# A change to a kernel

A Trainium2 kernel in raw Bass. Each change is traced through the code before it is run; then its result is given, and at the end why.

## The inputs

From the reference program:

~~~python
D_MODEL = 1024
BATCH = 1
SEQ = 256
DEPTH = 2
GLA_HEADS = 4
GLA_VW = D_MODEL // 2
GLA_DV = GLA_VW // GLA_HEADS
GLA_KW = GLA_VW // 2
GLA_DK = GLA_KW // GLA_HEADS
GLA_LORA = 16
GLA_TAU = 16.0
GLA_CHUNK = 64
RWKV_W = D_MODEL - GLA_VW
RWKV_HEAD = 64
RWKV_HEADS = RWKV_W // RWKV_HEAD
RWKV_W_LORA = 32
RWKV_A_LORA = 32
RWKV_G_LORA = 96
RWKV_LNX_EPS = 64e-5
ATT_HEADS = 8
ATT_HEAD = D_MODEL // ATT_HEADS
IDX_HEADS = 8
IDX_DIM = 64
TOPK_MAX = 256
Q_BLOCK = 128
ROPE_THETA = 10000.0
NEG = -1e30
PEER_HEADS = 8
PEER_DKEY = 128
PEER_NKEYS = 128
PEER_N_EXPERTS = PEER_NKEYS * PEER_NKEYS
PEER_TOPK = 16
PEER_TOKEN_BLOCK = 128
DN_ALPHA = (2 * DEPTH) ** 0.25
DN_BETA = (8 * DEPTH) ** -0.25
LN_EPS = 1e-5
N_EVEN = (DEPTH + 1) // 2
N_ODD = DEPTH // 2
GLA_SPLITS = (GLA_KW, GLA_KW, GLA_VW, GLA_VW, GLA_LORA)
RWKV_SPLITS = (RWKV_W, RWKV_W, RWKV_W, RWKV_W_LORA, RWKV_A_LORA, RWKV_G_LORA)
GLA_IN = sum(GLA_SPLITS)
RWKV_IN = sum(RWKV_SPLITS)
F32 = jnp.float32
def setup_inputs(seed=0):
    out = dict(first_inputs(seed))
    for name, value in second_inputs(seed + 1).items():
        if name != "x":
            out[name + "_2"] = value
    return out
def setup_inputs(seed=0):
    import zlib
    import numpy as np
    out = dict(_drawn_inputs(seed))
    spreads = {}
    factors = {'gla_a_b': 3.246,
     'rwkv_w2': 8.0,
     'rwkv_lnx_b': 2.705,
     'norm_mix_g_2': 3.392,
     'conv_b_2': 11.827,
     'conv_ln_g_2': 18.013,
     'conv_ln_b_2': 16.28,
     'hgrn_onorm_g_2': 8.0,
     'norm_xa_g_2': 8.0,
     'norm_mem_g_2': 7.655,
     'router_group_b_2': 64.0,
     'router_expert_b_2': 43.904,
     'final_norm_g_2': 7.858,
     'norm_ffn_g_2': 8.0,
     'router_group_w_2': 3.857,
     'router_expert_w_2': 3.713,
     'moe_w_gate_2': 3.492,
     'moe_w_up_2': 3.306,
     'moe_w_down_2': 3.3}
    for name, (base, spread) in spreads.items():
        noise = np.random.default_rng([zlib.crc32(name.encode()), seed]).standard_normal(out[name].shape)
        drawn = base * np.exp(spread * noise) if base else spread * noise
        out[name] = jnp.asarray(drawn.astype(out[name].dtype))
    for name, factor in factors.items():
        out[name] = (out[name] * factor).astype(out[name].dtype)
    return out
~~~

## The kernel

This version passes the check below. Parts that the changes do not touch are left out, as marked.

~~~python
from contextlib import ExitStack
import numpy as np
import concourse.bass as bass
from concourse import mybir
ALU = mybir.AluOpType
ACT = mybir.ActivationFunctionType
AXX = mybir.AxisListType.X
F32 = mybir.dt.float32
U32 = mybir.dt.uint32
I32 = mybir.dt.int32
F32R = mybir.dt.float32r
BF16 = mybir.dt.bfloat16
P = 128
T = 256
TT = T // P
D = 1024
KD = D // P
# ... lines 18 to 28 left out
NKEYS = 128
# ... lines 30 to 33 left out
NSLOT = 4
JC = 2
TG = 32
JG = 8
PEER_SLOTS = NKEYS // JC
# ... lines 39 to 73 left out
NCONST = _at
# ... lines 75 to 79 left out
SEQ = {}
_n = 0
for _i, _name in enumerate(FIX):
    SEQ[_name] = _n
# ... lines 84 to 115 left out
def two_blocks(nc, x, mem, consts, cols, rows, small, subk, wfix, peer, moe, gtab, ctab, kvtab, out):
# ... lines 117 to 119 left out
    xtok = nc.alloc_sbuf_tensor("xtok", [P, TT, D], F32)
    xT_at = -(-nc.sbuf_base // 32) * 32
    xT = nc.alloc_sbuf_tensor("xT", [P, KD, T], F32)
    xT_r = nc.alloc_sbuf_tensor_at("xT_rounded", [P, KD * T], F32R, offset=xT_at)
    con = nc.alloc_sbuf_tensor("con", [P, NCONST], F32)
# ... lines 125 to 134 left out
    ps = nc.alloc_psum_tensor("ps", [P, 8, 512], F32)
# ... lines 136 to 160 left out
    def bank(b, *shape):
        v = ps[:, b, :]
        n = 1
        for d in shape:
            n *= d
        v = v[:, 0:n] if shape else v
        if len(shape) == 2:
            return v.rearrange("p (a b) -> p a b", a=shape[0])
        if len(shape) == 3:
            return v.rearrange("p (a b c) -> p a b c", a=shape[0], b=shape[1])
        return v
# ... lines 172 to 180 left out
    def S(name):
        if name not in sems:
            sems[name] = nc.alloc_semaphore(name)
        return sems[name]
    full = [S(f"slot{s}_loaded") for s in range(NSLOT)]
# ... lines 186 to 207 left out
    def chunk_wait(pe, n):
        pe.wait_ge(full[n % NSLOT], 16 * (n // NSLOT + 1))
# ... lines 210 to 234 left out
        for tt in range(TT):
# ... lines 236 to 240 left out
    def take_transposed(dve, dst, use, gain=None):
        for tt in range(TT):
# ... lines 243 to 252 left out
    def pe_turn_tile(pe, src, use, tt):
        pe.wait_ge(S("z_ready"), TILE_Z[use] + tt + 1)
        for q in range(2):
            for k in range(4):
                c = (4 * q + k) * P
                last = pe.transpose(ps[:, 2 * tt + q, k * P:(k + 1) * P], src[:, tt, c:c + P], ident)
            last.then_inc(S("tile_turned"), 1)
    def pe_tile_taken(pe, use, tt):
        pe.wait_ge(S("tile_by_dve"), TILE_DVE[use] + tt + 1)
        pe.wait_ge(S("tile_by_act"), TILE_ACT[use] + tt + 1)
    def dve_take_tile(dve, use, tt):
        gain, bias = TILE_GAIN[use]
        if bias:
            dve.wait_ge(S("norm_cols_in"), 1)
        dve.wait_ge(S("tile_turned"), TILE_PE[use] + 2 * tt + 1)
        for k in range(4):
            dst, src = xT[:, k, tt * P:(tt + 1) * P], ps[:, 2 * tt, k * P:(k + 1) * P]
            if bias:
                last = dve.tensor_scalar(dst, src, col(gain, k), col(bias, k), ALU.mult, ALU.add)
            else:
                last = dve.tensor_scalar(dst, src, col(gain, k), None, ALU.mult)
        last.then_inc(S("tile_by_dve"), 1)
    def act_take_tile(act, use, tt):
        gain, bias = TILE_GAIN[use]
        if bias:
            act.wait_ge(S("norm_cols_in"), 1)
        act.wait_ge(S("tile_turned"), TILE_PE[use] + 2 * tt + 2)
        for k in range(4, 8):
            dst, src = xT[:, k, tt * P:(tt + 1) * P], ps[:, 2 * tt + 1, (k - 4) * P:(k - 3) * P]
            if bias:
                last = act.activation(dst, src, ACT.Identity, bias=col(bias, k), scale=col(gain, k))
            else:
                last = act.activation(dst, src, ACT.Copy, scale=col(gain, k))
        last.then_inc(S("tile_by_act"), 1)
# ... lines 287 to 303 left out
    def dve_rows_gained(dve, use, rows_in):
        dve.wait_ge(S("tile_turned"), TILE_PE[use] + 4)
        dve.wait_ge(S("lnrow_in"), rows_in)
        link(dve.tensor_tensor(xtok[:, :, :], xtok[:, :, :], over(lnrow[:, 0, :], 1, TT), ALU.mult))
        link(dve.tensor_tensor(xtok[:, :, :], xtok[:, :, :], over(lnrow[:, 1, :], 1, TT), ALU.add))
        dve.sem_inc(S("x_ready"), 1)
    def pe_channels(pe, w, c0, n, rhs, b, o, kd=KD):
# ... lines 311 to 316 stand in the diff
                             start=(k == 0), stop=(k == kd - 1))
        return last
    def slot(name, cols_, kd=KD):
        return ring[:, SEQ[name] % NSLOT, 0:kd * cols_].rearrange("p (k n) -> p k n", k=kd)
# ... lines 321 to 394 left out
    catT = A(12048, KD, T)
# ... lines 396 to 406 stand in the diff
    def even_clear(pool):
# ... lines 408 to 416 left out
                       rows[0:1, o:o + 2 * D].to_broadcast([P, 2 * D])).then_inc(S("lnrow_in"), 16)
# ... lines 418 to 427 stand in the diff
        pe.transpose(ps[:, 7, 0:n], lnrow[0:n, 0, 0:P], ident[0:n, 0:n]).then_inc(S("norm_rows_turned"), 1)
# ... lines 429 to 437 left out
        def pair_of_tiles(name):
            chunk_wait(pe, SEQ[name])
            for h in range(2):
                b = turn()
                for i in range(2):
                    last = pe_channels(pe, slot(name, 512), (2 * h + i) * P, P, xT, b, i * T)
                last.then_inc(mm, 1)
        def two_token_tiles(name):
            chunk_wait(pe, SEQ[name])
            for tt in range(TT):
                pe_tokens(pe, slot(name, 512), 0, 512, xT, tt, turn()).then_inc(mm, 1)
        pair_of_tiles("gqk")
        chunk_wait(pe, SEQ["gsm"])
        w = slot("gsm", 176)
        b = turn()
        pe_channels(pe, w, 0, 16, xT, b, 0)
        pe_channels(pe, w, 16, 32, xT, b, T).then_inc(mm, 1)
        b = turn()
# ... lines 456 to 462 stand in the diff
        last.then_inc(S("gz_mm"), 1)
# ... lines 464 to 467 left out
        for tt in range(TT):
# ... lines 469 to 472 left out
        for h2 in range(2):
            for i in range(2):
                for tt in range(TT):
                    q = slice(64 * h2, 64 * h2 + 64)
# ... lines 477 to 490 left out
        for tt in range(TT):
# ... lines 492 to 514 left out
        for tt in range(TT):
# ... lines 516 to 519 left out
        for tt in range(TT):
# ... lines 521 to 533 left out
        for tt in range(TT):
# ... lines 535 to 649 left out
        for tt in range(TT):
# ... lines 651 to 685 left out
        for tt in range(TT):
            pe.wait_ge(S("cat_ready"), tt + 1)
            for k in range(4):
                last = pe.transpose(ps[:, tt, k * P:(k + 1) * P], cat[:, tt, 512 + k * P:512 + (k + 1) * P], ident)
# ... lines 690 to 695 stand in the diff
    def even_scalar(act):
# ... lines 697 to 744 left out
        for tt in range(TT):
# ... lines 746 to 797 left out
        for tt in range(TT):
            act.wait_ge(S("tile_turned"), tt + 1)
            act.copy(catT[:, 0:4, tt * P:(tt + 1) * P], bank(6 + tt, 4, P)).then_inc(S("tile_by_act"), 1)
        for tt in range(TT):
            std_on_scalar(act, f"lnx.{tt}", lst[:, 1, 8 * tt:8 * tt + 8])
            act.wait_ge(S("tile_turned"), 3 + tt)
# ... lines 804 to 815 stand in the diff
# ... lines 816 to 818 left out
        for i in range(2):
            for c in range(NC64):
                q = slice(c * C64, (c + 1) * C64)
# ... lines 822 to 869 left out
        for tt in range(TT):
# ... lines 871 to 1044 left out
        for tt in range(TT):
# ... lines 1046 to 1061 left out
        for tt in range(TT):
            dve.wait_ge(S("eo_mm"), tt + 1)
            for h in range(2):
                xs = xtok[:, tt, 512 * h:512 * h + 512]
                last = dve.scalar_tensor_tensor(xs, xs, ALPHA, bank(4 + 2 * h + tt), ALU.mult, ALU.add)
# ... lines 1067 to 1073 stand in the diff
    cand = A(4096, TT, 8, 256)
    qTp = A(8192, 8, T)
# ... lines 1076 to 1101 left out
    def memory_turned(pe):
        pe.wait_ge(S("mem_normed"), 1)
        pe.wait_ge(S("h_gelu"), PEER_SLOTS)
        for tt in range(TT):
# ... lines 1106 to 1110 left out
    def memory_group(pe, g):
        name, h = ("xk0", "xk1", "xv0", "xv1")[g // 2], g % 2
        b = 5 if g == 7 else 4 + g % 4
        if h == 0:
            chunk_wait(pe, SEQ[name])
# ... lines 1116 to 1124 left out
        for tt in range(TT):
# ... lines 1126 to 1146 left out
        for tt in range(TT):
# ... lines 1148 to 1153 left out
        for tt in range(TT):
            last = dve.tensor_scalar(memtok[:, tt, :], memtok[:, tt, :], rsm_m[:, tt:tt + 1], None, ALU.mult)
        last.then_inc(S("mem_normed"), 1)
    def load_memory(pool):
        pool.wait_ge(S("h_mm"), JC * PEER_SLOTS)
        pool.dma_start(memtok, mem.rearrange("(a p) d -> p a d", p=P)).then_inc(S("mem_in"), 16)
    lnst2, lnst5 = A(23680, TT, 16), A(23648, TT, 16)
    xn1 = A(0, TT, D)
    GROUPS = T // 8
    SHARE = TG // 8
    BLOCK = JG // JC
    NB = 4
# ... lines 1166 to 1186 left out
    def u_raw(c, j):
        return half_slot(c % 4)[:, j * D:(j + 1) * D].rearrange("p (k e) -> p k e", k=KD)
# ... lines 1189 to 1206 stand in the diff
            for c in range(2):
                q = slice(64 * c, 64 * c + 64)
                for h4 in range(2):
                    for h in range(4):
                        last = pe.matmul(ps[:, 4 * tt + 2 * c + h4, h * P:(h + 1) * P],
                                         qTp[q, 4 * h4 + h, tt * P:(tt + 1) * P], skT[q, 4 * h4 + h, :],
                                         start=True, stop=True)
                    last.then_inc(S("psc_mm"), 1)
        hb, gb = PEER_SLOTS * l, GROUPS * l
        def experts_h(c):
            if c >= 2:
                pe.wait_ge(S("h_gelu"), hb + c - 1)
            for j in range(JC):
                m = JC * (hb + c) + j
                pe.wait_ge(S("w1_lo"), m + 1)
                for k in range(KD):
# ... lines 1223 to 1244 left out
        def tile_y(c, j, tt):
            m = JC * (hb + c) + j
            q = slice(tt * P, (tt + 1) * P)
            for h in range(2):
                d = slice(512 * h, 512 * h + 512)
                last = three_passes(pe, bank(4 + 2 * tt + h), (coef_hi[c % 2][:, j, q], coef_lo[c % 2][:, j, q]),
                                    (v_hi[m % NB][:, d], v_lo[m % NB][:, d]),
                                    c == 0 and j == 0, c == PEER_SLOTS - 1 and j == JC - 1)
            return last
        def experts_y(c):
            pe.wait_ge(S("coef"), hb + c + 1)
            for j in range(JC):
                m = JC * (hb + c) + j
                pe.wait_ge(S("w2_lo"), m + 1)
                for tt in range(TT):
# ... lines 1260 to 1271 stand in the diff
        for c in range(PEER_SLOTS):
            experts_h(c)
            if c == SLOTS_AT:
                turn_slots()
# ... lines 1276 to 1282 stand in the diff
        last_experts_y()
    def peer_scalar(act, l):
        hb, gb = PEER_SLOTS * l, GROUPS * l
        def round_x():
            act.wait_ge(S("tile_by_dve"), TILE_DVE[f"xtp{l}"] + 2)
            act.wait_ge(S("tile_by_act"), TILE_ACT[f"xtp{l}"] + 2)
            act.copy(xT_hi, xT[:, :, :]).then_inc(S("x_hi"), 1)
        round_x()
        for g in range(4):
            act.wait_ge(S("pq_mm"), 4 * l + g + 1)
            act.copy(qTp[:, 2 * g:2 * g + 2, :], bank(4 + g, 2, T)).then_inc(S("pq_ev"), 1)
        for b in range(8):
            tt, c, h4 = b // 4, b // 2 % 2, b % 2
            act.wait_ge(S("psc_mm"), 8 * l + b + 1)
            act.copy(s_sb[:, tt, 8 * c + 4 * h4:8 * c + 4 * h4 + 4, :], bank(b, 4, P)).then_inc(S("psc_ev"), 1)
        def split_u(c, j):
            m = JC * (hb + c) + j
            if j == 0:
                act.wait_ge(*u_loaded(l, c))
            if c >= 2:
                act.wait_ge(S("h_mm"), m - NB + 1)
            act.copy(u_hi[m % NB], u_raw(c, j)).then_inc(S("w1_hi"), 1)
        def gelu(c):
            q = c // BLOCK
            act.wait_ge(S("h_mm"), JC * (hb + c + 1))
            if c % BLOCK == 0 and q >= 2:
                act.wait_ge(h_stored[q % 2], 16 * (8 * l + q // 2))
            at = c % BLOCK * JC
            act.activation(h_out[q % 2][:, at:at + JC, :], bank(c % 2, JC, T), ACT.Gelu).then_inc(S("h_gelu"), 1)
            if c % BLOCK == BLOCK - 1:
                act.wait_ge(S("h_gelu"), hb + c + 1)
# ... lines 1314 to 1326 left out
        def split_v(c, j):
            m = JC * (hb + c) + j
            if j == 0:
                act.wait_ge(*v_loaded(l, c))
# ... lines 1331 to 1344 stand in the diff
            for j in range(JC):
                split_u(c, j)
        for c in range(PEER_SLOTS):
            if c + 2 < PEER_SLOTS:
                split_u(c + 2, 0)
            if c == PEER_SLOTS - 1:
# ... lines 1351 to 1354 left out
            if c + 2 < PEER_SLOTS:
# ... lines 1356 to 1361 left out
        for c in range(1, PEER_SLOTS):
# ... lines 1363 to 1369 left out
        for tt in range(TT):
            std_on_scalar(act, f"lnf{l}.{tt}", lnst2[:, tt, 14:15])
            if l == 0:
# ... lines 1373 to 1378 stand in the diff
        def split_x():
            dve.wait_ge(S("x_hi"), l + 1)
            dve.wait_ge(S("tile_by_act"), TILE_ACT[f"xtp{l}"] + 2)
            if l == 1:
                dve.wait_ge(S("kv_stored"), 32)
            dve.tensor_tensor(xT_lo, xT[:, :, :], xT_hi.bitcast(F32), ALU.subtract).then_inc(S("x_split"), 1)
        def residue_u():
            nonlocal done
            for j in range(JC):
                m = JC * (hb + done) + j
                dve.wait_ge(S("w1_hi"), m + 1)
                dve.tensor_tensor(u_lo[m % NB], u_raw(done, j), u_hi[m % NB].bitcast(F32), ALU.subtract)\
# ... lines 1391 to 1415 left out
        for tt in range(TT):
# ... lines 1417 to 1422 left out
        for tt in range(TT):
# ... lines 1424 to 1490 left out
        def residue_v(c, j):
            m = JC * (hb + c) + j
            dve.wait_ge(S("w2_hi"), m + 1)
            dve.tensor_tensor(v_lo[m % NB], v_raw(c, j), v_hi[m % NB].bitcast(F32), ALU.subtract).then_inc(S("w2_lo"), 1)
        def residue_coef(c):
            at = c % BLOCK * JC
            dve.wait_ge(S("coef_hi"), hb + c + 1)
            dve.tensor_tensor(coef_lo[c % 2], h_in[c // BLOCK % 2][:, at:at + JC, :], coef_hi[c % 2].bitcast(F32),
                              ALU.subtract).then_inc(S("coef"), 1)
        for c in range(PEER_SLOTS):
# ... lines 1501 to 1508 left out
        for tt in range(TT):
            dve.wait_ge(S("y_tile"), TT * l + tt + 1)
            for h in range(2):
# ... lines 1512 to 1517 stand in the diff
                dve_take_tile(dve, "xto", tt)
            else:
                dve.wait_ge(S("lnrow_in"), 64)
                link(dve.tensor_tensor(xtok[:, tt, :], xtok[:, tt, :], lnrow[:, 0, :], ALU.mult))
                link(dve.tensor_tensor(xtok[:, tt, :], xtok[:, tt, :], lnrow[:, 1, :], ALU.add))
                link(dve_tile_rms(dve, f"n1.{tt}", xtok[:, tt, :], lnst5[:, tt, :], xn1[:, tt, :]))
                dve.sem_inc(S("z_ready"), 1)
# ... lines 1525 to 1530 stand in the diff
        def load_u(c):
            if c >= 4:
                sp.wait_ge(S("w1_lo"), JC * (hb + c - 3))
            elif c % 2 == 0:
                last = before_peer[l]
                name, count = used[at_seq[last - (last - (3, 0)[c // 2]) % NSLOT]]
                sp.wait_ge(S(name), count)
            sp.dma_start(half_slot(c % 4), peer[hb + c, :, 0:2048]).then_inc(half_full[c % 4], 16)
        def load_v(c):
            if c >= 8:
                sp.wait_ge(S("w2_lo"), JC * (hb + c - 7))
            elif c < 4:
                sp.wait_ge(S("w1_lo"), JC * (hb + PEER_SLOTS - 4 + c + 1))
            elif c < 6:
                for q in range(2):
                    sp.wait_ge(h_stored[q], 16 * (8 * l + 8))
            else:
                sp.wait_ge(S("h_mm"), JC * (hb + PEER_SLOTS))
            sp.dma_start(half_slot(c % 8), peer[hb + c, :, 2048:4096]).then_inc(half_full[c % 8], 16)
        def load_block(b):
            q = b % 2
            if b >= 2:
                sp.wait_ge(S("coef"), hb + BLOCK * (b - 1))
            else:
                for n in range(2):
                    sp.wait_ge(g_stored[n], 16 * (4 * l + 4))
            sp.wait_ge(h_stored[q], 16 * (8 * l + b // 2 + 1))
# ... lines 1558 to 1576 left out
        for tt in range(TT):
# ... lines 1578 to 1593 left out
    def odd_tensor(pe):
        def into(n, tt):
            name, w = (("oqi", 512), ("okv", 328), ("oq0", 512), ("oq1", 512))[n]
            chunk_wait(pe, SEQ[name])
# ... lines 1598 to 1610 left out
        for tt in range(TT):
# ... lines 1612 to 1621 left out
        for tt in range(TT):
# ... lines 1623 to 1639 left out
        def turn_weights(tt):
            pe.wait_ge(S("odd_vector"), ODD_DVE["op"] + 4 * tt)
            for st in range(tt + 1):
                for h in range(8):
                    last = pe.transpose(ps[:, 2 * st + h // 4, (h % 4) * P:(h % 4 + 1) * P],
                                        logit[:, h, st * P:(st + 1) * P], ident)
            last.then_inc(S("odd_tensor"), 1)
        def attend(tt):
            pe.wait_ge(S("odd_vector"), ODD_DVE["opt_ev"] + 4 * tt)
            for h4 in range(2):
                b = (2, 3)[h4] if tt == 0 else h4
                for st in range(tt + 1):
                    last = pe.matmul(ps[:, b, :], kv_raw[:, st, P:2 * P], pT[:, st, h4 * 512:(h4 + 1) * 512],
                                     start=(st == 0), stop=(st == tt))
            last.then_inc(S("odd_tensor"), 1)
# ... lines 1655 to 1660 stand in the diff
        logits(0)
# ... lines 1662 to 1674 left out
    def odd_scalar(act):
# ... lines 1676 to 1681 left out
        for tt in range(TT):
# ... lines 1683 to 1694 left out
        weights(1)
# ... lines 1696 to 1702 stand in the diff
            a = rotA[:, 0:2 * n * half].rearrange("p (h e) -> p h e", e=half)
# ... lines 1704 to 1713 left out
        for tt in range(TT):
# ... lines 1715 to 1726 left out
        for tt in range(TT):
# ... lines 1728 to 1751 left out
        for tt in range(TT):
# ... lines 1753 to 1766 left out
            for st in range(tt + 1):
                for h4 in range(2):
                    last = dve.tensor_copy(pT[:, st, h4 * 512:(h4 + 1) * 512], bank(2 * st + h4))
# ... lines 1770 to 1775 left out
        for tt in range(TT):
            dve.wait_ge(S("oo_tile"), tt + 1)
            for h in range(2):
                xs = xtok[:, tt, 512 * h:512 * h + 512]
                last = dve.scalar_tensor_tensor(xs, xs, ALPHA, bank(4 + 2 * h + tt), ALU.mult, ALU.add)
# ... lines 1781 to 1787 stand in the diff
    gc, gr = A(0, TT, D), A(2048, TT, D)
# ... lines 1789 to 1810 left out
    mT = A(8312, KD, T)
    IN2 = ["w2f", "w2q", "w2a", "w2g", "w2i", "w2gr", "w2gc0", "w2gc1", "w2gq0", "w2gq1"]
# ... lines 1813 to 1816 left out
    def load_second(pool):
        pool.wait_ge(S("cat_ready"), 1)
# ... lines 1819 to 1829 stand in the diff
            if g >= 4:
                pe.wait_ge(S("in2_ev"), g - 3)
            if name in ("w2f", "w2q", "w2a", "w2g"):
                for i in range(2):
                    last = pe_channels(pe, slot(name, 512), (2 * h + i) * P, P, xT, g % 4, i * T)
            else:
                last = pe_tokens(pe, slot(name, 512), 0, 512, xT, h, g % 4)
            last.then_inc(S("in2_mm"), 1)
# ... lines 1838 to 1844 left out
        def turn_heads(src):
# ... lines 1846 to 1848 left out
            last.then_inc(st, 1)
        def turn_rows(src, b):
# ... lines 1851 to 1853 left out
            last.then_inc(st, 1)
        def earlier_blocks():
# ... lines 1856 to 1864 left out
            last.then_inc(st, 1)
        def state(c):
            q, tt = slice(C32 * (c % 4), C32 * (c % 4) + C32), c // 4
# ... lines 1868 to 1871 left out
            last.then_inc(st, 1)
        def output(tt):
            pe.wait_ge(S("second_vector"), M2_DVE["s2" if tt == 0 else "s6"])
            for h in range(4):
                last = pe.matmul(ps[:, 6 + tt, h * P:(h + 1) * P], ATm[:, h, tt, :], iv[:, tt, h * P:(h + 1) * P],
                                 start=True, stop=False, skip_group_check=True)
                for c in range(4 * tt, 4 * tt + 4):
                    if c > 0:
                        q = C32 * (c % 4)
# ... lines 1881 to 1888 stand in the diff
# ... lines 1889 to 1891 left out
        projection(8)
        earlier_blocks()
        projection(9)
        projection(10)
# ... lines 1896 to 1898 left out
        projection(11)
        state(2)
        state(3)
        projection(12)
        state(4)
        state(5)
        projection(13)
# ... lines 1906 to 1920 left out
        def branch(name, lhs, tt, b):
            chunk_wait(pe, SEQ[name])
# ... lines 1923 to 1925 left out
        def turn_merged(tt):
            pe.wait_ge(S("second_vector"), M2_DVE[f"m{tt}"])
            for k in range(KD):
                last = pe.transpose(ps[:, 2 * tt + k // 4, k % 4 * P:(k % 4 + 1) * P], gc[:, tt, k * P:(k + 1) * P], ident)
            last.then_inc(st, 1)
# ... lines 1931 to 1936 left out
        branch("ho", ohT, 0, 2).then_inc(st, 1)
        branch("co", ucT, 1, 4)
        turn_merged(0)
        branch("ho", ohT, 1, 6).then_inc(st, 1)
        for tt in range(TT):
# ... lines 1942 to 1955 stand in the diff
# ... lines 1956 to 1958 left out
        def projected(g):
            name, h = IN2[g // 2], g % 2
            dst, fn = dsts[name]
            act.wait_ge(S("in2_mm"), g + 1)
            if name in ("w2f", "w2q", "w2a", "w2g"):
# ... lines 1964 to 1973 left out
        def output_rows(tt):
            act.wait_ge(S("second_tensor"), M2_PE[f"o{tt}"])
# ... lines 1976 to 2004 left out
        act.wait_ge(S("second_tensor"), M2_PE["kd_t"])
# ... lines 2006 to 2013 left out
        act.wait_ge(S("second_tensor"), M2_PE["ct"])
# ... lines 2015 to 2024 left out
        act.wait_ge(S("second_tensor"), M2_PE["uc"])
        act.copy(ucT[:, :, P:T], bank(5, 4, P)).then_inc(sc, 1)
        projected(19)
        act.wait_ge(S("second_tensor"), M2_PE["oh"])
        act.copy(ohT[:, :, P:T], bank(7, 4, P)).then_inc(sc, 1)
        for tt in range(TT):
            act.wait_ge(S("second_tensor"), M2_PE[f"mt{tt}"])
# ... lines 2032 to 2040 stand in the diff
# ... lines 2041 to 2048 left out
        dve.wait_ge(S("tile_turned"), TILE_PE["xt1"] + 4)
# ... lines 2050 to 2107 left out
        def state_steps(*steps):
            for c in steps:
                dve.wait_ge(S("second_tensor"), M2_PE[f"st{c}"])
# ... lines 2111 to 2127 left out
        dve.wait_ge(S("second_tensor"), M2_PE["off"])
# ... lines 2129 to 2154 left out
        dve.wait_ge(S("second_tensor"), M2_PE["uc"])
        dve.tensor_copy(ucT[:, :, 0:P], bank(4, 4, P)).then_inc(sv, 1)
        dve.tensor_tensor(o_h, o_h, gsil, ALU.mult).then_inc(sv, 1)
        dve.wait_ge(S("second_tensor"), M2_PE["oh"])
        dve.tensor_copy(ohT[:, :, 0:P], bank(6, 4, P)).then_inc(sv, 1)
        for tt in range(TT):
            dve.wait_ge(S("second_tensor"), M2_PE[f"y{tt}"])
# ... lines 2162 to 2167 left out
            dve.wait_ge(S("second_tensor"), M2_PE[f"mt{tt}"])
            dve.tensor_copy(mT[:, 0:4, tt * P:(tt + 1) * P], bank(2 * tt, 4, P)).then_inc(sv, 1)
        for tt in range(TT):
# ... lines 2171 to 2176 stand in the diff
        for h in range(2):
            xs = xtok[:, tt, 512 * h:512 * h + 512]
            last = dve.tensor_tensor(xs, xs, bank(banks[h]), ALU.add)
        link(last)
    kxT, vx, qxT = A(4096, KD, T), A(6144, TT, D), A(8192, KD, T)
    sx, pxT, oxT = A(10240, 8, T), A(12288, 4, TT, T), A(14336, KD, T)
    lnst7 = A(18456, TT, 16)
    hx, hy = A(18440, 8), A(18448, 8)
    def load_memory_kv(pool):
        pool.wait_ge(S("kv_stored"), 32)
        pool.wait_ge(S("x_ready"), 5)
# ... lines 2188 to 2203 stand in the diff
                for e in range(2):
                    last = pe.matmul(ps[:, h, tt * T:(tt + 1) * T], qxT[:, 2 * h + e, tt * P:(tt + 1) * P],
                                     kxT[:, 2 * h + e, :], start=(e == 0), stop=(e == 1))
            last.then_inc(S("xs_ready"), 1)
        def turn_weights(h):
            pe.wait_ge(S("xp"), h + 1)
            for st in range(TT):
                for tt in range(TT):
                    last = pe.transpose(ps[:, 4 + h, st * T + tt * P:st * T + (tt + 1) * P],
                                        sx[:, 2 * h + tt, st * P:(st + 1) * P], ident)
            last.then_inc(S("xp_turned"), 1)
        def values(h):
            pe.wait_ge(S("xp_taken"), h + 1)
            for e in range(2):
                for st in range(TT):
# ... lines 2219 to 2226 stand in the diff
        logits(1)
        turn_weights(0)
        query(3)
# ... lines 2230 to 2236 left out
        turn_weights(3)
# ... lines 2238 to 2243 stand in the diff
                    if tt == 0 and h == 0 and k % 2 == 0:
                        pe.wait_ge(S("xo_in"), k // 2 + 1)
                    last = pe.matmul(bank(4 + 2 * h + tt), oxT[:, k, tt * P:(tt + 1) * P], w[:, k, :],
# ... lines 2247 to 2254 stand in the diff
        def exponentials(h):
            act.wait_ge(S("xs"), h + 1)
            for tt in range(TT):
                last = act.activation(sx[:, 2 * h + tt, :], ps[:, h, tt * T:(tt + 1) * T], ACT.Exp,
                                      bias=hx[:, 2 * h + tt:2 * h + tt + 1], scale=256 ** -0.5)
            last.then_inc(S("xexp"), 1)
        def take_weights(h):
            act.wait_ge(S("xp_turned"), h + 1)
            act.copy(pxT[:, h, :, :], bank(4 + h, 2, T)).then_inc(S("xp_taken"), 1)
        take_query(0)
        take_query(1)
        exponentials(0)
        take_query(2)
# ... lines 2268 to 2273 left out
        take_weights(2)
# ... lines 2275 to 2283 stand in the diff
            link(dve.tensor_reduce(m, bank(h, 2, T), AXX, ALU.max))
# ... lines 2285 to 2305 left out
        for tt in range(TT):
# ... lines 2307 to 2312 stand in the diff
    COLS_S = 2 * T + WINDOW
    NUNIT = 6
    w_hi, w_lo = ([AR(2048 * n + 1024 * m, 1024) for n in range(NUNIT)] for m in range(2))
    xs_hi, xs_lo = (AR(12288 + 8 * COLS_S * m, 8 * COLS_S).rearrange("p (k c) -> p k c", k=KD) for m in range(2))
# ... lines 2317 to 2325 left out
    both = A(R_AT + 392, TT, 32)
    cnt, upto, before, over_, nth = (A(R_AT + 456 + 32 * n, 32) for n in range(5))
# ... lines 2328 to 2357 left out
    def moe_full(kind, b):
        n = SEQ["moe"] + CHUNK_NO[kind, b]
        return full[n % NSLOT], 16 * (n // NSLOT + 1)
    def unit_raw(m):
        kind, b, i = UNITS[m]
        return ring[:, (SEQ["moe"] + CHUNK_NO[kind, b]) % NSLOT, 1024 * i:1024 * i + 1024]
    def first_done(b):
        return UNIT_NO["up", b, 3] + 1
    def down_done(b):
# ... lines 2367 to 2374 stand in the diff
                last = pe.matmul(ps[:, 4, 64 * tt:64 * tt + 36], xT[:, k, tt * P:(tt + 1) * P], w[:, k, :],
                                 start=(k == 0), stop=(k == KD - 1))
# ... lines 2377 to 2385 left out
        for k in range(KD):
# ... lines 2387 to 2434 left out
    def moe_scalar(act):
# ... lines 2436 to 2442 left out
        def window_hi(b):
            if b > 0:
# ... lines 2445 to 2452 stand in the diff
        for k in range(KD):
# ... lines 2454 to 2460 left out
        act.wait_ge(S("xs_lo"), KD)
# ... lines 2462 to 2504 left out
        take_rows(BLOCKS - 1)
# ... lines 2506 to 2513 stand in the diff
            last = dve.tensor_scalar(iota512[:, c * P:(c + 1) * P], K("iota"), float(c * P), None, ALU.add)
# ... lines 2515 to 2537 left out
        for tt in range(TT):
            last = dve.max(v8[:, tt, :], ing[:, tt, :])
        link(last)
        for tt in range(TT):
# ... lines 2542 to 2565 left out
        for tt in range(TT):
            last = dve.tensor_scalar(to_sorted[:, tt, :], iota512, pos[0][:, tt:tt + 1], None, ALU.is_equal)
        link(last)
        for tt in range(TT):
# ... lines 2570 to 2592 left out
        dve.wait_ge(S("xs_lo"), KD)
# ... lines 2594 to 2641 left out
        for tt in range(TT):
# ... lines 2643 to 2661 left out
        for tt in range(TT):
# ... lines 2663 to 2665 left out
    def load_moe(sp):
        base = SEQ["moe"]
        def load(n, of):
            s = (base + n) % NSLOT
            sp.dma_start(ring[:, s, :], of).then_inc(full[s], 16)
# ... lines 2671 to 2676 left out
        for n, (kind, b) in enumerate(CHUNKS):
            if n < NSLOT:
                name, count = used[at_seq[base + n - NSLOT]]
                sp.wait_ge(S(name), count)
            else:
                sp.wait_ge(S("mo_lo"), UNIT_NO[CHUNKS[n - NSLOT] + (3,)] + 1)
            if b == NEXP and not spare:
                sp.wait_ge(S("tables"), 1)
                spare += [sp.value_load(eq_i[0:1, q:q + 1], min_val=0, max_val=NEXP - 1) for q in range(3)]
# ... lines 2686 to 2689 left out
    def store(sp):
        for tt in range(TT):
            sp.wait_ge(S("out_ready"), tt + 1)
            sp.dma_start(out[tt * P:(tt + 1) * P, :], fo[:, tt, :]).then_inc(S("stored"), 16)
        sp.wait_ge(S("stored"), 32)
    def load_fixed(sp, first, last):
        for n in range(first, last):
            peer_done = [l for l in range(2) if 0 <= n - after_peer[l] < NSLOT]
            for l in peer_done:
                sp.wait_ge(S("w2_lo"), JC * (PEER_SLOTS * l + PEER_SLOTS - 6 + 2 * (n - after_peer[l])))
# ... lines 2700 to 2706 stand in the diff
            name = at_seq[n]
            s = SMALL_CHUNK.get(name, SLOT)
            sp.dma_start(ring[:, n % NSLOT, 0:s], wfix[FIX.index(name), :, 0:s]).then_inc(full[n % NSLOT], 16)
    with block_ctx as block:
        @block.sync
        def _(sp):
            load_fixed(sp, 0, after_peer[0])
            load_peer(sp, 0)
            load_fixed(sp, after_peer[0], after_peer[1])
            load_peer(sp, 1)
            load_fixed(sp, after_peer[1], SEQ["moe"])
            load_moe(sp)
            store(sp)
# ... lines 2720 to 2838 left out
~~~

## The check

Each version is built for the chip and then run in the instruction-level simulator with its race detector on. The run must end, and the outputs must be finite and agree with the reference within bounds. A version can fail by a data race, a semaphore race, a deadlock, NaN or inf, wrong values, a read of memory that it has not written, or a refusal by the build. The simulator fills memory that was never written with NaN and refuses most reads of bytes that still belong to an earlier tile. The race detector takes semaphore waits and drains, with what follows from them, as order. Queue order serves between TensorE's matmuls and transposes, except in the row-tile case below; on another engine it does not order a compute instruction's write after an earlier compute instruction's read, whatever the distance. It also counts as data races, when nothing orders them, two engines on one PSUM bank and 32-partition quadrant, reads included; two matmuls from different row tiles of one tiling mode into one bank and quadrant; and two Pool instructions in which different Q7 cores both read or both write the same 16 partitions, the cores being counted from each operand's start partition. A wait on an engine's compute instruction covers its earlier compute instructions. Most reads of SBUF or PSUM bytes last written under another tensor's name are refused, padding included.

## Change 1, to the kernel above

~~~diff
--- before.py
+++ after.py
@@ -311,6 +311,12 @@
         for k in range(kd):
             last = pe.matmul(ps[0:n, b, o:o + T], w[:, k, c0:c0 + n], rhs[:, k, :], start=(k == 0), stop=(k == kd - 1))
         return last
+    def pe_channels_tile(pe, w, c0, n, rhs, tt, b, o):
+        q = slice(tt * P, (tt + 1) * P)
+        for k in range(KD):
+            last = pe.matmul(ps[0:n, b, o + tt * P:o + (tt + 1) * P], w[:, k, c0:c0 + n], rhs[:, k, q],
+                             start=(k == 0), stop=(k == KD - 1))
+        return last
     def pe_tokens(pe, w, c0, n, lhs, tt, b, kd=KD):
         for k in range(kd):
             last = pe.matmul(ps[:, b, 0:n], lhs[:, k, tt * P:(tt + 1) * P], w[:, k, c0:c0 + n],
@@ -396,11 +402,12 @@
     lnst = A(21600, TT, 16)
     def even_loads(act):
         act.dma_start(xtok[:, :, :], x.rearrange("(a p) d -> p a d", p=P)).then_inc(S("x_in"), 16)
-        act.dma_start(con[:, 0:2 * P], consts[:, 0:2 * P]).then_inc(S("const_in"), 16)
+        act.dma_start(con[:, 0:2 * P], consts[:, 0:2 * P]).then_inc(S("ident_in"), 16)
         o = ROWS["mix0_g"][0]
         act.dma_start(lnrow[0:8 * len(NORM_COLS), 0, 0:P],
                       rows[0, o:o + D * len(NORM_COLS)].rearrange("(c p) -> c p", p=P)).then_inc(S("norm_rows_in"), 16)
-        act.dma_start(con[:, 2 * P:], consts[:, 2 * P:]).then_inc(S("const_in"), 16)
+        act.wait_ge(full[0], 16)
+        act.dma_start(con[:, 2 * P:], consts[:, 2 * P:]).then_inc(S("small_in"), 16)
         act.dma_start(colp[:, 0:NCOLS], cols).then_inc(S("small_in"), 16)
         act.dma_start(smallw[:, :], small).then_inc(S("small_in"), 16)
         act.dma_start(rowS[:, 0:1152], rows[0:1, 0:1152].to_broadcast([P, 1152])).then_inc(S("small_in"), 16)
@@ -418,10 +425,12 @@
     def load_sub_keys(pool, l):
         if l > 0:
             pool.wait_ge(S("psc_mm"), 8 * l)
+        else:
+            pool.wait_ge(S("small_in"), 64)
         pool.dma_start(skT[:, :, :], subk[l].rearrange("p (h n) -> p h n", h=8)).then_inc(S("subk_in"), 16)
     def even_tensor(pe):
         pe.wait_ge(S("x_in"), 16)
-        pe.wait_ge(S("const_in"), 32)
+        pe.wait_ge(S("ident_in"), 16)
         pe_transpose_tokens(pe, xtok, "xt0")
         n = 8 * len(NORM_COLS)
         pe.wait_ge(S("norm_rows_in"), 16)
@@ -456,7 +465,7 @@
         pe_channels(pe, w, 48, 32, xT, b, 0)
         pe_channels(pe, w, 80, 96, xT, b, T).then_inc(mm, 1)
         pe.wait_ge(ev, 3)
-        pe.wait_ge(S("small_in"), 48)
+        pe.wait_ge(S("small_in"), 64)
         for i in range(2):
             last = pe.matmul(ps[:, 4, i * T:(i + 1) * T], sw("gla_w2", 16)[:, i * P:(i + 1) * P], galT[0:16, :],
                              start=True, stop=True)
@@ -690,6 +699,8 @@
             last.then_inc(S("tile_turned"), 1)
             pe.wait_ge(S("tile_by_act"), 3 + tt)
             for h in range(2):
+                if (tt, h) == (1, 1):
+                    pe_turn_tile(pe, xtok, "xtp0", 0)
                 chunk_wait(pe, SEQ[f"eo{h}"])
                 last = pe_tokens(pe, slot(f"eo{h}", 512), 0, 512, catT, tt, 4 + 2 * h + tt)
             last.then_inc(S("eo_mm"), 1)
@@ -804,12 +815,11 @@
             act.copy(catT[:, 4:8, tt * P:(tt + 1) * P], bank(tt, 4, P)).then_inc(S("tile_by_act"), 1)
         for tt in range(TT):
             std_on_scalar(act, f"ln0.{tt}", lnst[:, tt, 14:15])
-        for tt in range(TT):
             act_take_tile(act, "xtp0", tt)
     def even_vector(dve):
         take_transposed(dve, xT, "xt0")
         dve.wait_ge(S("gz_mm"), 1)
-        dve.wait_ge(S("small_in"), 48)
+        dve.wait_ge(S("small_in"), 64)
         for i in range(2):
             last = dve.tensor_scalar(gl_la[:, i, :], ps[:, 4, i * T:(i + 1) * T], col("gla_b", i), None, ALU.add)
         last.then_inc(S("even_vector"), 1)
@@ -1067,7 +1077,6 @@
             link(last)
             link(dve_tile_ln(dve, f"ln0.{tt}", xtok[:, tt, :], lnst[:, tt, :]))
             dve.sem_inc(S("z_ready"), 1)
-        for tt in range(TT):
             dve_take_tile(dve, "xtp0", tt)
         dve_rows_gained(dve, "xtp0", 16)
     s_sb = A(0, TT, 16, NKEYS)
@@ -1189,18 +1198,21 @@
     def v_raw(c, j):
         return half_slot(c % 8)[:, j * D:(j + 1) * D]
     def peer_tensor(pe, l):
-        for tt in range(TT):
-            pe_turn_tile(pe, xtok, f"xtp{l}", tt)
+        chunk_wait(pe, SEQ[f"pq{l}0"])
         for tt in range(TT):
             pe_tile_taken(pe, f"xtp{l}", tt)
-        g = 0
-        for name in (f"pq{l}0", f"pq{l}1"):
-            chunk_wait(pe, SEQ[name])
-            for h in range(2):
+            for g in range(2):
                 for i in range(2):
-                    last = pe_channels(pe, slot(name, 512), (2 * h + i) * P, P, xT, 4 + g, i * T)
-                last.then_inc(S("pq_mm"), 1)
-                g += 1
+                    if (tt, g, i) == (0, 1, 1):
+                        pe_turn_tile(pe, xtok, f"xtp{l}", 1)
+                    last = pe_channels_tile(pe, slot(f"pq{l}0", 512), (2 * g + i) * P, P, xT, tt, 4 + g, i * T)
+                if tt == TT - 1:
+                    last.then_inc(S("pq_mm"), 1)
+        chunk_wait(pe, SEQ[f"pq{l}1"])
+        for g in range(2):
+            for i in range(2):
+                last = pe_channels(pe, slot(f"pq{l}1", 512), (2 * g + i) * P, P, xT, 6 + g, i * T)
+            last.then_inc(S("pq_mm"), 1)
         pe.wait_ge(S("pq_ev"), 4 * l + 4)
         pe.wait_ge(S("subk_in"), 16 * l + 16)
         for tt in range(TT):
@@ -1260,12 +1272,12 @@
                     last = tile_y(c, j, tt)
                 last.then_inc(S("y_mm"), 1)
         def last_experts_y():
-            c = PEER_SLOTS - 1
-            pe.wait_ge(S("coef"), hb + c + 1)
-            pe.wait_ge(S("w2_lo"), JC * (hb + c) + JC)
             for tt in range(TT):
-                for j in range(JC):
-                    last = tile_y(c, j, tt)
+                for c in (PEER_SLOTS - 2, PEER_SLOTS - 1):
+                    pe.wait_ge(S("coef"), hb + c + 1)
+                    for j in range(JC):
+                        pe.wait_ge(S("w2_lo"), JC * (hb + c) + j + 1)
+                        last = tile_y(c, j, tt)
                 last.then_inc(S("y_tile"), 1)
         pe.wait_ge(S("psc_ev"), 8 * l + 8)
         pe.wait_ge(S("x_split"), l + 1)
@@ -1276,7 +1288,7 @@
             for g in groups_at(c):
                 gates(g)
         pe.wait_ge(S("g_ev"), gb + GROUPS)
-        for c in range(PEER_SLOTS - 1):
+        for c in range(PEER_SLOTS - 2):
             experts_y(c)
             if l == 0 and c == MEMORY_AT + 20:
                 memory_turned(pe)
@@ -1331,14 +1343,14 @@
             if c == 1:
                 act.wait_ge(S("h_mm"), JC * (hb + PEER_SLOTS))
             if c >= 2:
-                act.wait_ge(S("y_mm"), m - NB + 1 - JC * l)
+                act.wait_ge(S("y_mm"), m - NB + 1 - 2 * JC * l)
             act.copy(v_hi[m % NB], v_raw(c, j)).then_inc(S("w2_hi"), 1)
         def round_coef(c):
             act.wait_ge(S("coef_full"), hb + c + 1)
             if c == 1:
                 act.wait_ge(S("h_mm"), JC * (hb + PEER_SLOTS))
             if c >= 2:
-                act.wait_ge(S("y_mm"), JC * (hb + c - 1 - l))
+                act.wait_ge(S("y_mm"), JC * (hb + c - 1 - 2 * l))
             at = c % BLOCK * JC
             act.copy(coef_hi[c % 2], h_in[c // BLOCK % 2][:, at:at + JC, :]).then_inc(S("coef_hi"), 1)
         for c in range(2):
@@ -1373,6 +1385,7 @@
                 act_take_tile(act, "xto", tt)
             else:
                 std_on_scalar(act, f"n1.{tt}", lnst5[:, tt, 14:15])
+                act_take_tile(act, "xt1", tt)
     def peer_vector(dve, l):
         hb, gb = PEER_SLOTS * l, GROUPS * l
         done, spent = 0, 0
@@ -1512,6 +1525,8 @@
                 xs = xtok[:, tt, 512 * h:512 * h + 512]
                 last = dve.scalar_tensor_tensor(xs, xs, ALPHA, bank(4 + 2 * tt + h), ALU.mult, ALU.add)
             link(last)
+            if (l, tt) == (1, 1):
+                dve_take_tile(dve, "xt1", 0)
             link(dve_tile_ln(dve, f"lnf{l}.{tt}", xtok[:, tt, :], lnst2[:, tt, :]))
             if l == 0:
                 dve.sem_inc(S("z_ready"), 1)
@@ -1525,6 +1540,7 @@
         if l == 0:
             dve_rows_gained(dve, "xto", 32)
         else:
+            dve_take_tile(dve, "xt1", 1)
             dve.sem_inc(S("x_ready"), 1)
     def load_peer(sp, l):
         hb, gb = PEER_SLOTS * l, GROUPS * l
@@ -1655,6 +1671,8 @@
         def project(tt):
             pe.wait_ge(S("odd_vector"), ODD_DVE["oo_ev"] + 4 * tt)
             for h in range(2):
+                if (tt, h) == (1, 1):
+                    pe_turn_tile(pe, xtok, "xtp1", 0)
                 chunk_wait(pe, SEQ[f"oo{h}"])
                 last = pe_tokens(pe, slot(f"oo{h}", 512), 0, 512, oT, tt, 4 + 2 * h + tt)
             last.then_inc(S("oo_tile"), 1)
@@ -1696,7 +1714,6 @@
         take_memory_group(act, 7)
         for tt in range(TT):
             std_on_scalar(act, f"ln1.{tt}", lnst3[:, tt, 14:15])
-        for tt in range(TT):
             act_take_tile(act, "xtp1", tt)
     def odd_vector(dve):
         def rotate(dst, src, n, half, cs, sn, dup=1):
@@ -1781,7 +1798,6 @@
             link(last)
             link(dve_tile_ln(dve, f"ln1.{tt}", xtok[:, tt, :], lnst3[:, tt, :]))
             dve.sem_inc(S("z_ready"), 1)
-        for tt in range(TT):
             dve_take_tile(dve, "xtp1", tt)
         dve_rows_gained(dve, "xtp1", 48)
     xn = lnrow
@@ -1819,11 +1835,18 @@
         o = ROWS["cln_g"][0]
         pool.dma_start(rowS[:, 0:1188], rows[0:1, o:o + 1188].to_broadcast([P, 1188])).then_inc(S("rows2_in"), 16)
     def mix2_tensor(pe):
-        for tt in range(TT):
-            pe_turn_tile(pe, xn1, "xt1", tt)
+        st = S("second_tensor")
+        chunk_wait(pe, SEQ["w2f"])
+        pe_turn_tile(pe, xn1, "xt1", 0)
         for tt in range(TT):
             pe_tile_taken(pe, "xt1", tt)
-        st = S("second_tensor")
+            for g in range(2):
+                for i in range(2):
+                    if (tt, g, i) == (0, 1, 1):
+                        pe_turn_tile(pe, xn1, "xt1", 1)
+                    last = pe_channels_tile(pe, slot("w2f", 512), (2 * g + i) * P, P, xT, tt, g, i * T)
+                if tt == TT - 1:
+                    last.then_inc(S("in2_mm"), 1)
         def projection(g):
             name, h = IN2[g // 2], g % 2
             chunk_wait(pe, SEQ[name])
@@ -1881,8 +1904,8 @@
                         last = pe.matmul(ps[q:q + C32, 6 + tt, h * P:(h + 1) * P], qd[:, h, c * C32:(c + 1) * C32],
                                          S32[c - 1][:, h, :], start=False, stop=True, skip_group_check=True)
             last.then_inc(st, 1)
-        for g in range(4):
-            projection(g)
+        projection(2)
+        projection(3)
         for g in range(4, 8):
             projection(g)
             score_row(2 * g - 8)
@@ -1942,14 +1965,14 @@
             pe.wait_ge(S("second_vector"), M2_DVE[f"mt_e{tt}"])
             pe.wait_ge(S("second_scalar"), M2_ACT[f"mt_e{tt}"])
             for h in range(2):
+                if (tt, h) == (1, 1):
+                    pe_turn_tile(pe, xn, "xxt", 0)
                 chunk_wait(pe, SEQ[f"mo{h}"])
                 last = pe_tokens(pe, slot(f"mo{h}", 512), 0, 512, mT, tt, 4 * tt + h)
                 if (tt, h) == (0, 0):
                     turn_merged(1)
             last.then_inc(S("mo_mm"), 1)
     def mix2_scalar(act):
-        for tt in range(TT):
-            act_take_tile(act, "xt1", tt)
         act.wait_ge(S("lb_in"), 1)
         act.activation(lbc[:, 0, :], lbc[:, 0, :], ACT.Sigmoid).then_inc(S("lb_sig"), 1)
         dsts = {"w2f": (f_, ACT.Sigmoid), "w2q": (qs, ACT.Silu), "w2a": (aT, ACT.Copy), "w2g": (sgT, ACT.Sigmoid),
@@ -2032,9 +2055,8 @@
             act.copy(mT[:, 4:8, tt * P:(tt + 1) * P], bank(2 * tt + 1, 4, P)).then_inc(sc, 1)
         for tt in range(TT):
             std_on_scalar(act, f"nx.{tt}", lnst6[:, tt, 14:15])
+            act_take_tile(act, "xxt", tt)
     def mix2_vector(dve):
-        for tt in range(TT):
-            dve_take_tile(dve, "xt1", tt)
         sv = S("second_vector")
         link(dve.tensor_tensor(lbc[:, 0, :], colp[:, COLS["lb0"][0]:COLS["lb0"][0] + 4],
                                colp[:, COLS["lb1"][0]:COLS["lb1"][0] + 4], ALU.subtract))
@@ -2171,6 +2193,7 @@
             add_to_x(dve, S("mo_mm"), tt, (4 * tt, 4 * tt + 1))
             link(dve_tile_rms(dve, f"nx.{tt}", xtok[:, tt, :], lnst6[:, tt, :], xn[:, tt, :]))
             dve.sem_inc(S("z_ready"), 1)
+            dve_take_tile(dve, "xxt", tt)
         dve.sem_inc(S("x_ready"), 1)
     def add_to_x(dve, done, tt, banks):
         dve.wait_ge(done, tt + 1)
@@ -2188,16 +2211,22 @@
         pool.dma_start(kxT, kvtab[0].rearrange("p (k t) -> p k t", k=KD)).then_inc(S("kv_in"), 16)
         pool.dma_start(vx, kvtab[1].rearrange("p (a d) -> p a d", a=TT)).then_inc(S("kv_in"), 16)
     def xa_tensor(pe):
-        for tt in range(TT):
-            pe_turn_tile(pe, xn, "xxt", tt)
-        for tt in range(TT):
-            pe_tile_taken(pe, "xxt", tt)
         def query(h):
             name = f"xq{h // 2}"
             chunk_wait(pe, SEQ[name])
             for i in range(2):
                 last = pe_channels(pe, slot(name, 512), (2 * (h % 2) + i) * P, P, xT, 4 + h, i * T)
             last.then_inc(S("xa_mm"), 1)
+        chunk_wait(pe, SEQ["xq0"])
+        for tt in range(TT):
+            pe_tile_taken(pe, "xxt", tt)
+            for h in range(2):
+                for i in range(2):
+                    if (tt, h, i) == (0, 1, 1):
+                        pe_turn_tile(pe, xn, "xxt", 1)
+                    last = pe_channels_tile(pe, slot("xq0", 512), (2 * h + i) * P, P, xT, tt, 4 + h, i * T)
+                if tt == TT - 1:
+                    last.then_inc(S("xa_mm"), 1)
         def logits(h):
             pe.wait_ge(S("xa_ev"), h + 1)
             for tt in range(TT):
@@ -2219,8 +2248,6 @@
                     last = pe.matmul(ps[:, h, e * T:(e + 1) * T], vx[:, st, h * T + e * P:h * T + (e + 1) * P],
                                      pxT[:, h, st, :], start=(st == 0), stop=(st == TT - 1))
             last.then_inc(S("xv_mm"), 1)
-        query(0)
-        query(1)
         pe.wait_ge(S("kv_in"), 32)
         logits(0)
         query(2)
@@ -2238,6 +2265,8 @@
         values(3)
         for tt in range(TT):
             for h in range(2):
+                if (tt, h) == (1, 1):
+                    pe_turn_tile(pe, xn, "xft", 0)
                 chunk_wait(pe, SEQ[f"xo{h}"])
                 w = slot(f"xo{h}", 512)
                 for k in range(KD):
@@ -2247,8 +2276,6 @@
                                      start=(k == 0), stop=(k == KD - 1))
             last.then_inc(S("xo_mm"), 1)
     def xa_scalar(act):
-        for tt in range(TT):
-            act_take_tile(act, "xxt", tt)
         def take_query(h):
             act.wait_ge(S("xa_mm"), h + 1)
             act.copy(qxT[:, 2 * h:2 * h + 2, :], bank(4 + h, 2, T)).then_inc(S("xa_ev"), 1)
@@ -2275,9 +2302,8 @@
         take_weights(3)
         for tt in range(TT):
             std_on_scalar(act, f"nf.{tt}", lnst7[:, tt, 14:15])
+            act_take_tile(act, "xft", tt)
     def xa_vector(dve):
-        for tt in range(TT):
-            dve_take_tile(dve, "xxt", tt)
         def maxima(h):
             dve.wait_ge(S("xs_ready"), h + 1)
             m = hx[:, 2 * h:2 * h + 2]
@@ -2307,6 +2333,7 @@
             add_to_x(dve, S("xo_mm"), tt, (4 + tt, 6 + tt))
             link(dve_tile_rms(dve, f"nf.{tt}", xtok[:, tt, :], lnst7[:, tt, :], xn[:, tt, :]))
             dve.sem_inc(S("z_ready"), 1)
+            dve_take_tile(dve, "xft", tt)
         dve.sem_inc(S("x_ready"), 1)
     BLOCKS = NEXP + 3
     WINDOW = 128
@@ -2367,8 +2394,8 @@
         return UNIT_NO["down", b, 3] + 1
     def moe_tensor(pe):
         for tt in range(TT):
-            pe_turn_tile(pe, xn, "xft", tt)
-        for tt in range(TT):
+            if tt == 1:
+                pe_turn_tile(pe, xn, "xft", 1)
             pe_tile_taken(pe, "xft", tt)
             w = sw("router").rearrange("p (k n) -> p k n", k=KD)
             for k in range(KD):
@@ -2445,8 +2472,6 @@
                 act.wait_ge(S("mo_used"), first_done(b - 1))
             at = act.value_load(tab_i[0:1, b:b + 1], min_val=0, max_val=2 * T)
             act.copy(x_hi_b, xs_hi[:, :, bass.ds(at, WINDOW)].bitcast(F32)).then_inc(S("mo_x_hi"), 1)
-        for tt in range(TT):
-            act_take_tile(act, "xft", tt)
         act.copy(xn_hi, xn[:, :, :]).then_inc(S("xn_hi"), 1)
         for m in range(4):
             split_hi(m)
@@ -2506,8 +2531,6 @@
         for tt in range(TT):
             std_on_scalar(act, f"fn.{tt}", lnst8[:, tt, 14:15])
     def moe_vector(dve):
-        for tt in range(TT):
-            dve_take_tile(dve, "xft", tt)
         dve.wait_ge(S("xn_hi"), 1)
         dve.tensor_tensor(xn_lo, xn[:, :, :], xn_hi.bitcast(F32), ALU.subtract).then_inc(S("xn_lo"), 1)
         for c in range(4):
@@ -2700,7 +2723,7 @@
             if at_seq[n] in ("pq00", "pq01"):
                 sp.wait_ge(pairs[1].mm, 30)
             if n == 1:
-                sp.wait_ge(S("x_in"), 16)
+                sp.wait_ge(full[0], 16)
             if n >= NSLOT and not peer_done:
                 name, count = used[at_seq[n - NSLOT]]
                 sp.wait_ge(S(name), count)
~~~

### Trace

1. Hunks in order.
- `pe_channels_tile` is new: eight matmuls into `ps[0:n, b, o + tt*P ...]`, 128 columns.
- `even_loads`, `load_sub_keys`, `even_tensor`: `const_in` becomes `ident_in` (16) plus a fourth `small_in` increment; `act.wait_ge(full[0], 16)` is added; waits rise to 64.
- The `eo` loop: turn of `xtp0` tile 0 (banks 0, 1) before the last `eo` product. ACT and DVE take each tile inside the norm loop.
- `peer_tensor`: takes tile by tile, `pq{l}0` into banks 4 and 5, `pq{l}1` into 6 and 7.
- `last_experts_y` covers two slots; `experts_y` runs to 62; `y_mm` offsets become `2 * JC * l` and `2 * l`.
- `xt1` takes move into `peer_scalar` and `peer_vector`.
- `project`, `odd_scalar`, `odd_vector`: the same for `xtp1`.
- `mix2_tensor`: `w2f` by tiles in banks 0 and 1; turn of `xxt` tile 0 in the `mo` loop.
- `xa_tensor`: `xq0` by tiles in banks 4 and 5; turn of `xft` tile 0 in the `xo` loop.
- `moe_tensor`: router per tile in bank 4; takes removed from moe.
- `load_fixed`: n == 1 waits `full[0]`.

2. Do the start-up waits hold? `small_in` has four DMA increments printed, 4 * 16 = 64, and each changed wait asks 64, the full total. `ident_in` has one DMA and a wait of 16. `full[0]` reaches 16 from chunk 0, which `load_fixed` starts with no wait printed for n = 0, so ACT's new wait and SP's wait both end. Whether an unseen line still waits on `const_in` or on `small_in` at 48 is not shown; the verdict does not rest on it.

3. Does partial-tile accumulation damage neighbours in a bank? `start=True` clears the has_written bits of the whole bank, not its data, as the Trainium skill's PSUM page states. In `pe_channels_tile` each group of eight matmuls finishes before the next begins: bank 4 receives columns 0:128, then 256:384, later 128:256, then 384:512. No group is open when another clears, so the sums stand.

4. Does the early turn into banks 0 and 1 in the `eo` loop collide? Before (tt, h) = (1, 1), PE has met `pe.wait_ge(S("tile_by_act"), 3 + tt)` at 4, which covers ACT's copies out of banks 0 and 1. The turn waits `z_ready` for tile 0, which DVE sends after `eo_mm` 1, and PE already sent that at tt = 0. No cycle appears here.

5. `peer_tensor(0)` against DVE's second tile: who still reads banks 4 to 7? The `eo` products go to `4 + 2 * h + tt`: tt = 0 uses banks 4 and 6, tt = 1 uses banks 5 and 7. DVE reads them by `bank(4 + 2 * h + tt)` after `eo_mm`.
DVE's order is now: wait `eo_mm` 1, read 4 and 6, norm, `z_ready`, `dve_take_tile(dve, "xtp0", 0)`, then wait `eo_mm` 2, read 5 and 7, norm, `z_ready`, take tile 1.
PE's order: `eo` (1, 0) into bank 5, turn tile 0, `eo` (1, 1) into bank 7, `eo_mm` 2, then `chunk_wait`, then `pe_tile_taken(pe, "xtp0", 0)`.
That wait needs `tile_by_dve` and `tile_by_act` at base + 1 each. DVE's increment comes from the tile 0 take, before its tt = 1 reads; ACT's says nothing of DVE's later work.
PE then runs g = 0, i = 0 and 1 into bank 4, which DVE has finished reading. At g = 1, i = 0 it writes bank 5 columns 0:128 with `start=True`.

6. Is anything between that orders it? The next wait on DVE is in `pe_turn_tile(pe, xtok, f"xtp{l}", 1)`, which needs `z_ready` base + 2, sent after the tt = 1 norm. But it stands at (tt, g, i) = (0, 1, 1), one trip after the bank 5 write of i = 0. `pe_channels_tile` holds no wait. The chunk wait comes from a weight load, and the printed waits of that load, `pairs[1].mm` and a slot's earlier use, name no DVE step of the second tile.
So PE's write of bank 5 and DVE's `scalar_tensor_tensor` read of bank 5 over the same 128 partitions are unordered. The PSUM page says two engines on one bank and quadrant are a collision, and here the bytes coincide as well: the `eo` result of tile 1 may be overwritten before it is added.

7. Does the same shape recur? In layer 1, `project` uses `4 + 2 * h + tt` again, DVE reads 5 and 7 at tt = 1 after taking `xtp1` tile 0, and `peer_tensor(1)` writes bank 5 at (0, 1, 0): the same race. In `xa_tensor`, `mo` tile 1 lies in banks 4 and 5, read by `add_to_x(dve, S("mo_mm"), tt, (4 * tt, 4 * tt + 1))` after the `xxt` tile 0 take; `xq0` writes bank 4 at (0, 0, 0) and bank 5 at (0, 1, 0), both ahead of the turn of tile 1. That is a further collision.

8. `mix2_tensor` uses banks 0 and 1 for `w2f`. Tile 0's transposes there were taken by DVE and ACT before `pe_tile_taken` passes, tile 1's go to banks 2 and 3, and the last expert sums sit in 4 to 7. This place is clean. Its early DVE take of `xt1` tile 0 waits on a PE instruction issued after every expert product, so earlier PE reads are covered.

9. Router: tt = 0 writes bank 4 after DVE took `xft` tile 0; `xo` tile 1 is in banks 5 and 7, so bank 4 was already read. Tile 1 is turned first at tt = 1. Closed.

10. Expert counts: layer 0 gives 62 * 2 = 124 `y_mm` increments. For c = 63, j = 1, m = 127, the wait is 127 - 4 + 1 = 124, met. For l = 1, m = 255: 252 - 4 = 248 = 2 * 124, met. `round_coef(63)` waits 2 * 62 = 124. No hang.

11. Weighing: no deadlock or illegal operand was found in printed lines. The bank 5 overlap is unordered on every schedule and comes first, in `peer_tensor(0)`; wrong values could follow, but the race detector should meet the pair as such. The forecast is a data race on PSUM bank 5 between the `pq00` matmul and DVE's residual read.

Verdict before the run: it fails with a data race (chance of passing: 4 in 100).

### Result

The version failed with a data race.

~~~text
PsumBankConflict: PSUM bank conflict (core 0): PE WRITE(ps) and the earlier DVE READ(ps) both use PSUM bank 5, partitions 0-31, and nothing orders them: the earlier instruction is DVE instruction #263 and engine PE is only synchronized with DVE instructions through #262.
Prior Instruction I-23698 : DVE TensorScalarPtr wait:S[eo_mm]>=2 out=[dt.float32@xtok_set+1024:[[2048, 128], [1, 512]]] in=[dt.float32@xtok_set+1024:[[2048, 128], [1, 512]], 1.4142135623730951, dt.float32@ps_set+2560:[[4096, 128], [1, 512]]] op0=AluOpType.mult reverse0=False op1=AluOpType.add reverse1=False apply_transpose=False is_tensor_scalar_addr=False is_scalar_tensor_tensor=True is_tensor_tensor_scan=False negate_second_output=False 
Current Instruction I-6797 :  PE Matmult out=[dt.float32@ps_set+2560:[[4096, 128], [1, 128]]] in=[dt.float32@xT_set:[[2048, 128], [1, 128]], dt.float32@ring_set+4352:[[16384, 128], [1, 128]]] start_tensor_calc=True stop_tensor_calc=False tile_size=(128, 128) tile_position=(0, 0) 
~~~

## Trying a fix

Steps 5 and 6 found this: DVE #263 is the `eo_mm` 2 residual read, PE's Matmult the `pq00` write at (0, 1, 0). Step 7's repeats need cures too: `z_ready` for tile 1 must precede bank 5 in `peer_tensor`, bank 4 in `xa_tensor`.

~~~diff
--- before.py
+++ after.py
@@ -1204,5 +1204,5 @@
             for g in range(2):
                 for i in range(2):
-                    if (tt, g, i) == (0, 1, 1):
+                    if (tt, g, i) == (0, 1, 0):
                         pe_turn_tile(pe, xtok, f"xtp{l}", 1)
                     last = pe_channels_tile(pe, slot(f"pq{l}0", 512), (2 * g + i) * P, P, xT, tt, 4 + g, i * T)
@@ -2223,5 +2223,5 @@
             for h in range(2):
                 for i in range(2):
-                    if (tt, h, i) == (0, 1, 1):
+                    if (tt, h, i) == (0, 0, 0):
                         pe_turn_tile(pe, xn, "xxt", 1)
                     last = pe_channels_tile(pe, slot("xq0", 512), (2 * h + i) * P, P, xT, tt, 4 + h, i * T)
~~~

DVE sends `z_ready` for tile 1 after both residual reads, so the turn's wait now orders them before the first write of banks 5 or 4. PE has already issued `eo_mm` 2, `oo_tile` 2 or `mo_mm` 2, so no cycle arises, and semaphore counts stay as they were. Tile 0's early turns and the tiled products remain. The remaining risk is a second fault in the widely moved takes or in left-out readers, which the first race hid. Chance of passing: 85 in 100.

The patched version passed the check.

The run confirms that the patched version passes in the simulator; it was not run on a chip. The patch cures the fault. It gives up some overlap: of three groups of eight products before tile 1's turn, `peer_tensor` keeps two and `xa_tensor` none. No run tested the `xa_tensor` hunk alone. The cause's "must precede" holds only while `pq` and `xq0` keep their banks.

## Why change 1 failed

A per-tile wait covers only what the other engine did before that tile's increment. In `peer_tensor` and `xa_tensor`, `pe_tile_taken` for tile 0 says nothing of DVE's residual reads for tile 1, and while `pq` and `xq0` keep their banks those reads need a wait on something DVE signals after them, such as tile 1's `z_ready` or its take.

In the passing kernel both tiles were turned and taken before any `pq` product, so the same `4 + g` was covered.

A chip could be harmed if the two overlap in time: the Trainium skill's PSUM page makes one bank and quadrant accessed by two engines at once a hardware collision with wrong data, and the `eo` product could be overwritten before it is added (not run).

The trace in hindsight. The forecast was right. Steps 5 and 6 decided it, and they hold. Step 6 inferred, with part of the loading code left out, that the chunk wait carries no order on DVE's second tile; the message settles that for the failing pair. Step 2 left unseen waits on `const_in` open; the patched version keeps those hunks and passes, so the simulator finds no fault there. Step 7's further races, in `peer_tensor(1)` and in `xa_tensor` on banks 4 and 5, follow from the printed lines but were never reached by a failing run. The patched version has neither: the turn at (0, 1, 0) serves both layers, and the one at (0, 0, 0) comes before `xq0` writes the banks of `mo` tile 1.

To carry over. When a wait for all tiles is split into one per tile, list the PSUM banks that the consumer of the later tile still reads, and check that no product issued after only the first tile's wait writes one of them in the same quadrant, unless another wait orders it after the read.
